# A change to a kernel

A Trainium2 kernel in raw Bass. Each change is traced through the code before it is run; then its result is given, and at the end why.

## The inputs

From the reference program:

~~~python
D_MODEL = 1024
BATCH = 1
SEQ = 256
DEPTH = 2
DEC_BATCH = 8
DEC_SEQ = 1
PAST_LEN = 2048
PAGE_SIZE = 128
HD_A = 64
H_A = D_MODEL // HD_A
D_A = H_A * HD_A
W_LORA = 64
A_LORA = 64
G_LORA = 128
A_COLS = 3 * D_A + W_LORA + A_LORA + G_LORA
RWKV_GN_EPS = 6.4e-4
HD_B = 128
H_B = D_MODEL // HD_B
D_B = H_B * HD_B
CONV_W = 4
GDN_CHUNK = 64
B_COLS = 4 * D_B + 2 * H_B
IN_COLS = A_COLS + B_COLS + 2 * D_MODEL
D_FF = 2816
N_SUB = 3
FFN_RES = 0.5
RMS_EPS = 1e-6
kernel_name = 'hybrid_rwkv7_gdn_macaron_decoder_step'
_drawn_inputs = setup_inputs
def setup_inputs(seed: int = 0) -> dict:
    key = jax.random.key(seed)
    ks = jax.random.split(key, 40)
    f32 = jnp.float32
    def nrm(k, shape, s):
        return jax.random.normal(k, shape, f32) * s
    def uni(k, shape, lo, hi):
        return jax.random.uniform(k, shape, f32, minval=lo, maxval=hi)
    return {
        'x_prompt': nrm(ks[0], (BATCH, SEQ, D_MODEL), 1.0),
        'x_sample': nrm(ks[1], (DEC_BATCH, DEC_SEQ, D_MODEL), 1.0),
        'c_prompt': nrm(ks[2], (BATCH, D_MODEL), 1.0),
        'c_sample': nrm(ks[3], (DEC_BATCH, D_MODEL), 1.0),
        'state_rwkv_shift': nrm(ks[4], (DEPTH, DEC_BATCH, A_COLS), 1.0),
        'state_rwkv_wkv': nrm(ks[5], (DEPTH, DEC_BATCH, H_A, HD_A, HD_A), 0.1),
        'state_gdn_conv': nrm(ks[6], (DEPTH, DEC_BATCH, CONV_W - 1, 3 * D_B), 0.5),
        'state_gdn_ssm': nrm(ks[7], (DEPTH, DEC_BATCH, H_B, HD_B, HD_B), 0.05),
        'w_ada': nrm(ks[8], (DEPTH, D_MODEL, 3 * N_SUB * D_MODEL), 0.5 * D_MODEL ** -0.5),
        'b_ada': nrm(ks[9], (DEPTH, 3 * N_SUB * D_MODEL), 0.02),
        'norm_pre': 1.0 + nrm(ks[10], (DEPTH, N_SUB, D_MODEL), 0.1),
        'norm_post': 1.0 + nrm(ks[11], (DEPTH, N_SUB, D_MODEL), 0.1),
        'ffn_up': nrm(ks[12], (DEPTH, 2, D_MODEL, 2 * D_FF), D_MODEL ** -0.5),
        'ffn_down': nrm(ks[13], (DEPTH, 2, D_FF, D_MODEL), D_FF ** -0.5),
        'w_in': nrm(ks[14], (DEPTH, D_MODEL, IN_COLS), D_MODEL ** -0.5),
        'w_out': nrm(ks[15], (DEPTH, D_MODEL, D_MODEL), D_MODEL ** -0.5),
        'rwkv_mu': uni(ks[16], (DEPTH, A_COLS), 0.0, 1.0),
        'rwkv_w0': uni(ks[17], (DEPTH, D_A), -6.0, -1.0),
        'rwkv_w2': nrm(ks[18], (DEPTH, W_LORA, D_A), 0.5 * W_LORA ** -0.5),
        'rwkv_a0': nrm(ks[19], (DEPTH, D_A), 0.1),
        'rwkv_a2': nrm(ks[20], (DEPTH, A_LORA, D_A), A_LORA ** -0.5),
        'rwkv_g2': nrm(ks[21], (DEPTH, G_LORA, D_A), G_LORA ** -0.5),
        'rwkv_k_k': 0.85 + nrm(ks[22], (DEPTH, D_A), 0.05),
        'rwkv_k_a': 1.0 + nrm(ks[23], (DEPTH, D_A), 0.05),
        'rwkv_r_k': nrm(ks[24], (DEPTH, H_A, HD_A), 0.1),
        'rwkv_ln_w': 1.0 + nrm(ks[25], (DEPTH, D_A), 0.1),
        'rwkv_ln_b': nrm(ks[26], (DEPTH, D_A), 0.02),
        'gdn_conv': nrm(ks[27], (DEPTH, CONV_W, 3 * D_B), CONV_W ** -0.5),
        'gdn_a_log': jnp.log(uni(ks[28], (DEPTH, H_B), 1.0, 16.0)),
        'gdn_dt_bias': jnp.log(jnp.expm1(uni(ks[29], (DEPTH, H_B), 0.001, 0.1))),
        'gdn_norm_w': 1.0 + nrm(ks[30], (DEPTH, HD_B), 0.1),
    }
def setup_inputs(seed=0):
    import zlib
    import numpy as np
    out = dict(_drawn_inputs(seed))
    spreads = {}
    factors = {'rwkv_ln_b': 8.0}
    for name, (base, spread) in spreads.items():
        noise = np.random.default_rng([zlib.crc32(name.encode()), seed]).standard_normal(out[name].shape)
        drawn = base * np.exp(spread * noise) if base else spread * noise
        out[name] = __import__('jax').numpy.asarray(drawn.astype(out[name].dtype))
    for name, factor in factors.items():
        out[name] = (out[name] * factor).astype(out[name].dtype)
    return out
~~~

## The kernel

This version passes the check below. Parts that the changes do not touch are left out, as marked.

~~~python
import itertools
from contextlib import ExitStack
import concourse.bass as bass
from concourse import mybir
F32, F32R = mybir.dt.float32, mybir.dt.float32r
ALU = mybir.AluOpType
ACT = mybir.ActivationFunctionType
AX_X = mybir.AxisListType.X
P = 128
DEPTH, D = 2, 1024
NT = D // P
NPR, NS = 256, 8
T = NPR + NS
# ... lines 14 to 89 left out
def edge_pieces(l, sub):
    return EDGE if (l, sub) in ((0, 0), (0, 1), (0, 2), (1, 0)) else 0
def weight_plan():
# ... lines 93 to 96 left out
    def edge(l, sub):
        if edge_pieces(l, sub):
            edges.append(len(plan))
        plan.extend(units(edge_pieces(l, sub)))
# ... lines 101 to 119 left out
def ring_slots(plan, in_mixing, edges):
    ended, count = [-1] * RING, [0] * RING
    slot, before, nth_load = ([0] * len(plan) for _ in range(3))
# ... lines 123 to 137 left out
def build(nc, I, O):
    ctx = ExitStack()
    with ctx:
# ... lines 141 to 154 left out
        mean_all = sb("mean_all", P)
# ... lines 156 to 161 left out
        carry = sb("carry", T)
# ... lines 163 to 291 left out
        banks = [ctx.enter_context(nc.psum_tensor(f"bank{n}", [P, 512], F32)) for n in range(8)]
# ... lines 293 to 366 left out
        gc_sp = signal("gc_sp")
# ... lines 368 to 447 left out
        def pair_cols(both, n, w, side, u=None):
# ... lines 449 to 572 left out
        slot, before, nth_load = ring_slots(plan, in_mixing, edges)
# ... lines 574 to 601 left out
        with nc.Block() as block:
            @block.sync
            def _(sp):
# ... lines 605 to 609 left out
            def _(pool):
# ... lines 611 to 623 left out
                pool.memset(mean_all[:, :], 1.0 / D).then_inc(pool_done.sem, pool_done.one())
# ... lines 625 to 627 left out
                pool.memset(carry[:, :], 1.0).then_inc(pool_chain.sem, pool_chain.one())
                pool.wait_ge(pool_chain.sem, pool_chain.all())
                pool.memset(carry[:, 0:NPR].rearrange("p (c t) -> p c t", t=C)[:, :, 0:1], 0.0).then_inc(pool_chain.sem, pool_chain.one())
                pool.wait_ge(pool_chain.sem, pool_chain.all())
                pool.memset(carry[:, NPR:T], 0.0).then_inc(pool_chain.sem, pool_chain.one())
# ... lines 633 to 649 left out
            def _(pe):
# ... lines 651 to 662 left out
            def _(dve):
# ... lines 664 to 679 left out
            def _(sp):
# ... lines 681 to 708 left out
                                         (O["sample_rwkv_shift"][m, 4:8].rearrange("b (j f) -> (b j) f", f=P), 104, 2),
                                         (O["prompt_gdn_conv"][m, 0].rearrange("i (j f) -> (i j) f", f=P), 72, 3)):
                        sp.dma_start(dst, last[0:rows, n, :]).then_inc(side_out.sem, side_out.one())
                    for n in range(2):
                        for b in range(4):
                            sp.dma_start(O["sample_gdn_conv"][m, 4 * n + b, 2].rearrange("(j f) -> j f", f=P),
                                         last[24 * b:24 * b + 24, 4 + n, :]).then_inc(side_out.sem, side_out.one())
                ends_layer = 0
                lora_layer = 0
                for n in sorted(range(len(plan)), key=lambda n: before[n]):
                    if lora_layer < DEPTH and before[n] >= where[(lora_layer, "down0", 3 * NT - 1)]:
                        sp.wait_ge(lin_done.sem, done((lora_layer, "down0", 3 * NT - 1)))
                        for name, rows in (("w2", HALVES[0]), ("a2", HALVES[1])):
                            sp.dma_start(lora_w2a2[rows, :], I["rwkv_" + name][lora_layer]).then_inc(lora_in.sem, lora_in.one())
                        lora_layer += 1
                    if ends_layer < DEPTH and before[n] >= where[(ends_layer, *TILES[LAST_AT + 2])]:
                        ends(ends_layer)
                        ends_layer += 1
                    load(n)
            for l in range(DEPTH):
                @block.tensor
                def _(pe):
                    def mm(out, lhsT, rhs, start=True, stop=True):
                        return pe.matmul(out, lhsT, rhs, start=start, stop=stop)
                    def weights(key):
                        m, n = split_no[key], where[key]
                        kt, cols = tile_size(*key[1:])
                        pe.wait_ge(lo_ready.sem, lo_ready.nth(m + 1))
                        return (w_hi[:, m % HI, 0:kt * cols].rearrange("p (k n) -> p k n", k=kt),
                                ring_r[:, slot[n], 0:kt * cols].rearrange("p (k n) -> p k n", k=kt))
                    def linear(out, key, x_hi, x_lo, start=True, stop=True):
                        hi, lo = weights((l, *key))
                        kt = tile_size(*key)[0]
                        for k in range(kt):
                            mm(out, hi[:, k, :], x_hi[:, k, :], start and k == 0, False)
                            mm(out, hi[:, k, :], x_lo[:, k, :], False, False)
                            i = mm(out, lo[:, k, :], x_hi[:, k, :], False, stop and k == kt - 1)
                        i.then_inc(lin_done.sem, lin_done.one())
                    def enter(outs, keys, x_hi):
                        both = [weights((l, *key)) for key in keys]
                        for k in range(NT):
                            pe.wait_ge(h_ready.sem, h_ready.next(pe))
                            for out, (hi, lo) in zip(outs, both):
                                mm(out, hi[:, k, :], x_hi[:, k, :], k == 0, False)
                                mm(out, hi[:, k, :], h_lo[:, k, :], False, False)
                                i = mm(out, lo[:, k, :], x_hi[:, k, :], False, k == NT - 1)
                                if k == NT - 1:
                                    i.then_inc(lin_done.sem, lin_done.one())
                    def ada_piece():
                        b, u = divmod(next(pe_piece), ADA_UNITS + 1)
                        if u == ADA_UNITS:
                            pe.wait_ge(ada_evicted.sem, ada_evicted.nth(b + 1))
                            for g in range(2):
                                i = mm(banks[7][:, 256 + 2 * NROW * g:256 + 2 * NROW * (g + 1)], ada_rows[:, g * P:(g + 1) * P], sel[:, :])
                            i.then_inc(ada_sum.sem, ada_sum.one())
                            return
                        n = where[(ada[b][0], "ada", ADA_UNITS * ada[b][1] + u)]
                        if u == 0 and b:
                            pe.wait_ge(ada_taken.sem, ada_taken.nth(b))
                        loaded(pe, n)
                        w = ring[:, slot[n], :].rearrange("p (k a g n) -> p k g a n", k=2, a=2, g=2)
                        for g in range(4):
                            i = mm(banks[7][32 * g:32 * g + 32, 0:ADA_N // 2], c32[:, 2 * u + g % 2, :], w[:, g % 2, g // 2],
                                   u == 0, u == ADA_UNITS - 1)
                        i.then_inc(lin_done.sem, lin_done.one())
                    def ada_pieces(n):
                        for _ in range(n):
                            ada_piece()
                    def parameters():
                        pe.wait_ge(rows_in.sem, rows_in.next(pe, 17))
                        for g, rows in enumerate((120, 83, 96)):
                            pe.transpose(banks[4][:, g * P:g * P + rows], prow[0:rows, g, :], ident[0:rows, 0:rows])
                        for n in range(2):
                            pe.transpose(banks[5][:, n * 104:(n + 1) * 104], strow[0:104, n, :], ident[0:104, 0:104])
                        for n in range(6):
                            out = banks[5][:, 208 + n * 96:304 + n * 96] if n < 3 else banks[6][:, (n - 3) * 96:(n - 2) * 96]
                            tr = pe.transpose(out, strow[0:96, 2 + n, :], ident[0:96, 0:96])
                        tr.then_inc(tr_done.sem, tr_done.one())
                    def mean_square(buf=h):
                        for k in range(NT):
# ... lines 789 to 794 stand in the diff
                        for t in range(FT):
                            if t == 0:
                                enter([banks[2 * g][:, 0:T] for g in range(2)], [(f"up{i_ffn}", g) for g in range(2)], hi_ffn)
                            for g in range(2 if t else 0):
                                if t >= 2:
                                    read = gate_taken if g == 0 else hid_ready
                                    pe.wait_ge(read.sem, read.at(i_ffn * FT + t - 1))
                                linear(banks[2 * g + t % 2][:, 0:T], (f"up{i_ffn}", 2 * t + g), hi_ffn, h_lo)
                            ada_pieces(ffn_pieces(l, i_ffn, t))
                            if i_ffn == 1 and t % 2 and t // 2 < H_B:
                                n = t // 2
                                rows, e = slice(32 * (n % 4), 32 * (n % 4) + NS), n // 4
                                if n:
                                    pe.wait_ge(s2_done.sem, s2_done.at(n))
                                else:
                                    pe.wait_ge(vnx_ready.sem, vnx_ready.next(pe))
                                for g in range(2):
                                    i = mm(banks[4 + g][:, :], krow[rows, e, :], vnx[rows, e, 4 * g:4 * g + 4, :].rearrange("p b v -> p (b v)"))
                                i.then_inc(s2_pe.sem, s2_pe.one())
                            if i_ffn == 1 and l + 1 < DEPTH and t == 2 * H_B + 1:
                                pe.wait_ge(s2_done.sem, s2_done.at(H_B))
                                parameters()
                        pe.wait_ge(hid_ready.sem, hid_ready.at((i_ffn + 1) * FT))
                        base = 0 if i_ffn == 0 else out_base[1]
                        for o in range(NT):
                            if o >= 4:
                                pe.wait_ge(out_taken.sem, out_taken.at(base + o - 3))
                            for n, (k0, kt) in enumerate(DOWN):
                                linear(banks[o % 4][:, 0:T], (f"down{i_ffn}", 3 * o + n), hid_hi[:, k0:k0 + kt],
                                       hid_lo[:, k0:k0 + kt], n == 0, n == 2)
                            if i_ffn == 0:
                                ada_pieces(ffn_pieces(l, 0, FT + o))
                        pe.wait_ge(out_taken.sem, out_taken.at(base + 5))
                        mean_square()
                        edge_begins(2 * i_ffn)
                    out_base = (0, NT + PROJ + NT)
                    if l == 0:
                        pe.wait_ge(sel_ready.sem, sel_ready.next(pe))
                        pe.wait_ge(pool_done.sem, pool_done.nth(2))
                        pe.wait_ge(c_ready.sem, c_ready.next(pe))
                        ada_pieces(ADA_UNITS)
                        mean_square()
                        ada_pieces(1 + ADA_UNITS)
                        parameters()
# ... lines 839 to 846 stand in the diff
                            if k == 0:
                                pe.wait_ge(out_taken.sem, out_taken.at(NT))
                                enter([banks[g][:, 0:T] for g in range(2)], TILES[0:2], hi_in)
                            return
                        elif k - 2 < A_TILES:
                            pe.wait_ge(shifted.sem, shifted.at(k - 1))
                        else:
                            pe.wait_ge(out_taken.sem, out_taken.at(NT + k - 1))
                        linear(banks[k % 2][0:tile_size(*TILES[k])[1], 0:T], TILES[k], hi_in, h_lo)
                    def loras(s):
                        if s == 0:
                            pe.wait_ge(lora_x.sem, lora_x.next(pe))
                            pe.wait_ge(lora_in.sem, lora_in.nth(2 * (l + 1)))
                            pe.wait_ge(gate_in.sem, gate_in.next(pe))
                        for j in (2 * s, 2 * s + 1):
                            for g, half in enumerate(HALVES):
                                if s:
                                    pe.wait_ge(lora_taken.sem, lora_taken.at(2 * (j - 2) + g + 1))
                                mm(banks[2 + 2 * (j % 2) + g][:, 0:T], lora_w2a2[half, j * P:(j + 1) * P], pa[half, 24, :]).then_inc(lora_done.sem, lora_done.one())
                    def prep(j, s):
                        if s == 1:
                            pe.wait_ge(kksq.sem, kksq.at(j + 1))
                            if j:
                                pe.wait_ge(bon_taken.sem, bon_taken.at(j))
                            mm(banks[6][:, 0:NPR], ones_half[:, :], sq_t).then_inc(kkss.sem, kkss.one())
                        if s == 3:
                            pe.wait_ge(ops_ready.sem, ops_ready.at(j + 1))
                            mm(banks[6][:, 0:NPR], ones_half[:, :], rkk).then_inc(bonss.sem, bonss.one())
                            if j:
                                pe.wait_ge(prod_act.sem, prod_act.at(j))
                                pe.wait_ge(prod_dve.sem, prod_dve.at(j))
                            else:
                                pe.wait_ge(lora_taken.sem, lora_taken.at(2 * NT))
                            for c in range(NC):
                                t0, t1 = c * C, (c + 1) * C
                                for hf in HALVES:
                                    r_k = pa[hf, j:j + NT + 1:NT, t0:t1]
                                    mm(banks[4][hf, 2 * t0:2 * t1].rearrange("p (a t) -> p a t", a=2), b_f[hf, t0:t1], r_k)
                                    mm(banks[5][hf, 2 * t0:2 * t1].rearrange("p (a t) -> p a t", a=2), kd_f[hf, t0:t1], r_k)
                                    mm(banks[3][hf, t0:t1], pa[hf, 2 * NT + j, t0:t1], ident64[hf, :])
                                    mm(banks[3][hf, 256 + t0:256 + t1], kd_f[hf, t0:t1], ident64[hf, :])
                                    i = mm(banks[2][hf, t0:t1], b_f[hf, t0:t1], ident64[hf, :])
                            i.then_inc(prod_done.sem, prod_done.one())
                    def rwkv_seq(c, s):
                        t0, t1 = c * C, (c + 1) * C
                        m_old = m_st[c % 2]
                        if s == 0:
                            if c:
                                pe.wait_ge(m_ready.sem, m_ready.at(c))
                            else:
                                pe.wait_ge(inv_c.sem, inv_c.at(2))
                                pe.wait_ge(inv_t.sem, inv_t.at(4))
                            for j in range(NT):
                                u = j * NC + c
                                for hf in HALVES:
                                    out = banks[2][hf, j * C:(j + 1) * C]
                                    if c:
                                        mm(out, pa[hf, NT + j, t0:t1], m_old[hf, j, :], True, False)
                                    i = mm(out, prod_k[hf, u, C:2 * C], pa[hf, 2 * NT + j, t0:t1], c == 0, True)
                            i.then_inc(ws_done.sem, ws_done.one())
                        if s == 1:
                            pe.wait_ge(ws_taken.sem, ws_taken.at(c + 1))
                            for j in range(NT):
                                for hf in HALVES:
                                    i = mm(banks[3][hf, j * C:(j + 1) * C], prod_b[hf, j * NC + c, C:2 * C], ws_a[hf, j, :])
                            i.then_inc(us_done.sem, us_done.one())
                        if s == 2:
                            pe.wait_ge(us_taken.sem, us_taken.at(c + 1))
                            for j in range(NT):
                                u = j * NC + c
                                for hf in HALVES:
                                    out = banks[4][hf, j * C:(j + 1) * C]
                                    mm(out, btok[hf, u, :], us_a[hf, j, :], True, False)
                                    i = mm(out, ktok[hf, u, :], pa[hf, 2 * NT + j, t0:t1], False, True)
                            i.then_inc(m_done.sem, m_done.one())
                            if c:
                                pe.wait_ge(y_taken.sem, y_taken.at(c))
                            for j in range(NT):
                                u = j * NC + c
                                for hf in HALVES:
# ... lines 927 to 1099 left out
                        i.then_inc(gw_pe.sem, gw_pe.one())
                    w_of((1, 3), (2, 3))
                    for c in range(NC):
                        if c == 1:
                            pe.wait_ge(sg_taken.sem, sg_taken.at(1))
                        if c == 2:
                            pe.wait_ge(qk_taken.sem, qk_taken.at(1))
                        for m in range(4):
                            for hf in HALVES:
                                i = mm(banks[(4, 5, 6, 1)[c]][hf, m * P:(m + 1) * P], g_lt[hf, NC * m + c, :], g_bv(hf, m, c))
                        i.then_inc(gw_pe.sem, gw_pe.one())
                    if l == 0:
                        pe.wait_ge(ada_taken.sem, ada_taken.nth(ADA_MIX + ADA_FFN - 4))
                    else:
                        pe.wait_ge(ada_taken.sem, ada_taken.nth(len(ada)))
                    w_of((2,), (7, 0))
                    def attend(c):
                        vn = [[g_vn[hf, m, :] if c else g_bv(hf, m, 0) for m in range(4)] for hf in HALVES]
                        for m in range(4):
                            for hd, hf in enumerate(HALVES):
                                i = mm(banks[5 + hd][:, m * P:(m + 1) * P], g_kd(hf, m, c), vn[hd][m])
                        i.then_inc(gc_sp.sem, gc_sp.one())
                        if c:
                            pe.wait_ge(gc_yc.sem, gc_yc.at(c))
                        y_c = [[banks[b][:, m * C:(m + 1) * C] for m in range(4)] for b in Y_BANKS]
                        for hd in range(2 if c else 0):
                            for m in range(4):
                                mm(y_c[hd][m], g_states[(c - 1) % 2][:, 4 * hd + m, :], qk[:, 4 * hd + m, 3 + c * C:3 + (c + 1) * C], m == 0, False)
                        for m in range(4):
                            for hd, hf in enumerate(HALVES):
                                i = mm(y_c[hd][m], vn[hd][m], g_at[hf, NC * m + c, :], c == 0, c == 0 or m == 3)
                        i.then_inc(gc_y.sem, gc_y.one())
                    def sample_rows():
                        pe.wait_ge(zeroed.sem, zeroed.next(pe))
                        for n in range(H_B):
                            g, e = n % 4, n // 4
                            rows = slice(32 * g, 32 * g + NS)
                            mm(banks[3][rows, e * P:(e + 1) * P], qk[:, 16 + n, 259:267], ident[:, :])
                            i = mm(banks[3][rows, 256 + e * P:256 + (e + 1) * P], qk[:, 8 + n, 259:267], ident[:, :])
                        i.then_inc(sp_tr.sem, sp_tr.one())
                    def sample_reads(n):
                        g, e = n % 4, n // 4
                        pe.wait_ge(gs_in[n % 3].sem, gs_in[n % 3].next(pe))
                        for b in range(NS):
                            i = mm(banks[2][32 * g:32 * g + 2 * NS, e * P:(e + 1) * P], z_both[:, n * NS + b, :, :].rearrange("p w c -> p (w c)"),
                                   gs_seen[n % 3][:, b, :], b == 0, b == NS - 1)
                        i.then_inc(sp_pe.sem, sp_pe.one())
                    def post_sum(c):
                        pe.wait_ge(post_sq.sem, post_sq.at(c + 1))
                        if c == 0:
                            pe.wait_ge(sp_rows.sem, sp_rows.at(1))
                        elif c < NC:
                            pe.wait_ge(post_rs.sem, post_rs.at(c))
                        square = post_t[c][1]
                        bank = banks[3 if c < NC else 0][:, 0:512 if c < NC else 64]
                        mm(bank, ones_all[:, :], square.rearrange("p n t -> p (n t)")).then_inc(post_ss.sem, post_ss.one())
                    pe.wait_ge(gu_dve.sem, gu_dve.at(2))
                    attend(0)
                    sample_rows()
                    for c in range(1, NC):
                        first, *others = ((0, 1), (2, 3, 4), (5, 6, 7))[c - 1]
                        sample_reads(first)
                        post_sum(c - 1)
                        for n in others:
                            sample_reads(n)
                        pe.wait_ge(gw_act.sem, gw_act.at(2))
                        pe.wait_ge(gc_s.sem, gc_s.at(c))
                        for m in range(4):
                            for hd, hf in enumerate(HALVES):
                                n = 4 * hd + m
                                i = mm(banks[0][hf, m * P:(m + 1) * P], wt[:, c, n, :], g_states[(c - 1) % 2][:, n, :])
                        i.then_inc(gc_ws.sem, gc_ws.one())
                        pe.wait_ge(gc_vn.sem, gc_vn.at(c))
                        attend(c)
                    pe.wait_ge(yr_ready.sem, yr_ready.next(pe))
                    for e in range(2):
                        i = mm(banks[2][:, 4 * NS * e:4 * NS * (e + 1)], yrow[:, e, :], ysel[:, :])
                    i.then_inc(yr_pe.sem, yr_pe.one())
                    post_sum(NC - 1)
                    samples(10)
# ... lines 1180 to 1185 stand in the diff
                        if o >= 4:
                            pe.wait_ge(out_taken.sem, out_taken.at(base + o - 3))
                        linear(banks[o % 4][:, 0:T], ("out", o), hi_out, h_lo)
# ... lines 1189 to 1195 stand in the diff
                    def row_load(dst, src):
                        act.dma_start(dst, src).then_inc(rows_in.sem, rows_in.one())
                    def tiles(ap):
                        return ap.rearrange("(j f) -> j f", f=P)
                    def load_parameters(m):
                        row_load(prow[0:72, 0, :], tiles(I["b_ada"][m]))
                        row_load(prow[72:96, 0, :], I["norm_pre"][m].rearrange("s (j f) -> (s j) f", f=P))
                        row_load(prow[96:120, 0, :], I["norm_post"][m].rearrange("s (j f) -> (s j) f", f=P))
                        row_load(prow[0:26, 1, :], tiles(I["rwkv_mu"][m]))
                        for n, name in enumerate(("w0", "a0", "k_k", "k_a")):
                            row_load(prow[26 + 8 * n:34 + 8 * n, 1, :], tiles(I["rwkv_" + name][m]))
                        row_load(prow[58:66, 1, :], I["rwkv_r_k"][m].rearrange("(j g) d -> j (g d)", g=2))
                        for n, name in enumerate(("ln_w", "ln_b")):
                            row_load(prow[66 + 8 * n:74 + 8 * n, 1, :], tiles(I["rwkv_" + name][m]))
                        row_load(prow[82:83, 1, :], tiles(I["gdn_norm_w"][m]))
                        row_load(prow[0:96, 2, :], I["gdn_conv"][m].rearrange("i (j f) -> (i j) f", f=P))
                        row_load(adt[0:8, 0:1], I["gdn_a_log"][m].rearrange("(h a) -> h a", a=1))
                        row_load(adt[0:8, 1:2], I["gdn_dt_bias"][m].rearrange("(h a) -> h a", a=1))
                        row_load(strow[0:104, 0:2, :],
                                 I["state_rwkv_shift"][m].rearrange("(n b) (j f) -> (b j) n f", n=2, f=P))
                        row_load(strow[0:96, 2:8, :],
                                 I["state_gdn_conv"][m].rearrange("b i (j f) -> (b i j) f", f=P).rearrange("(n q) f -> q n f", n=6))
                        act.dma_start(O["sample_gdn_conv"][m, :, 0:2, :], I["state_gdn_conv"][m, :, 1:3, :]).then_inc(st_out.sem, st_out.one())
                    def ada_piece():
                        b, u = divmod(next(act_piece), ADA_UNITS + 1)
                        if u == ADA_UNITS - 1:
                            act.wait_ge(lin_done.sem, done((ada[b][0], "ada", ADA_UNITS * ada[b][1] + u)))
                            act.copy(ada_rows[:, :], banks[7][:, 0:ADA_N // 2]).then_inc(ada_evicted.sem, ada_evicted.one())
                            act.wait_ge(ada_evicted.sem, ada_evicted.all())
                        elif u == ADA_UNITS:
                            act.wait_ge(ada_sum.sem, ada_sum.nth(b + 1))
                            act.copy(modv[:, 4 * ada[b][1]:4 * ada[b][1] + 4, :],
                                     banks[7][:, 256:256 + 4 * NROW].rearrange("p (m r) -> p m r", m=4)).then_inc(ada_taken.sem, ada_taken.one())
                            act.wait_ge(ada_taken.sem, ada_taken.all())
                    def ada_pieces(n):
                        for _ in range(n):
                            ada_piece()
                    def rsqrt(out, ss, scale, eps):
                        act.activation(out, ss, ACT.Ln, bias=epsc[:, eps:eps + 1], scale=scale).then_inc(act_chain.sem, act_chain.one())
                        act.wait_ge(act_chain.sem, act_chain.all())
                        return act.activation(out, out, ACT.Exp, scale=-0.5)
                    def square_input(start=False, m=None):
                        for j in range(NT):
                            if j == 0 or not start:
                                act.wait_ge(x_ready.sem, x_ready.next(act))
                            act.activation(h[:, j, :], xT[:, j, :], ACT.Square).then_inc(sq_ready.sem, sq_ready.one())
                            if m and j == 6:
                                ada_pieces(edge_pieces(*m))
                        if start:
                            ada_pieces(ADA_UNITS)
                        normalise()
                    def enter(sub, hi):
                        for j in range(NT):
                            act.wait_ge(scaled.sem, scaled.next(act))
                            act.activation(hi[:, j, 0:NPR], h[:, j, 0:NPR], ACT.Identity,
                                           bias=modv[:, 3 * NT * sub + j, 0:1]).then_inc(cut_ready.sem, cut_ready.one())
                    def normalise():
                        act.wait_ge(ss_done.sem, ss_done.next(act))
                        rsqrt(rs[:, :], banks[0][:, 0:T], 1.0, 0).then_inc(rs_ready.sem, rs_ready.one())
                        act.wait_ge(rs_ready.sem, rs_ready.all())
                    def leave(o, bank, key, sub, square, scale=1.0):
                        act.wait_ge(lin_done.sem, done((l, *key)))
                        act.activation(square, bank[:, 0:T], ACT.Square, scale=scale).then_inc(sq_ready.sem, sq_ready.one())
                        act.activation(y[:, o, 0:NPR], bank[:, 0:NPR], ACT.Copy, scale=mod_g[:, NT * sub + o, 0:1])
                        act.copy(y[:, o, NPR:T], bank[:, NPR:T]).then_inc(out_taken.sem, out_taken.one())
                    def ffn(i_ffn):
                        enter(2 * i_ffn, hi_ffn)
                        act.preload_act_table_set(SILU_TANH)
                        for t in range(FT):
                            if t:
                                ada_pieces(ffn_pieces(l, i_ffn, t - 1))
                            for g in range(2):
                                ahead(act, high, (l, f"up{i_ffn}", 2 * t + g))
                            act.wait_ge(lin_done.sem, done((l, f"up{i_ffn}", 2 * t)))
                            if t >= 2:
                                act.wait_ge(hid_ready.sem, hid_ready.at(i_ffn * FT + t - 1))
                            act.activation(silu_g[:, t % 2, :], banks[t % 2][:, 0:T], ACT.Silu).then_inc(gate_taken.sem, gate_taken.one())
                            act.wait_ge(gate_taken.sem, gate_taken.all())
                            if i_ffn == 1:
                                state_piece(t)
# ... lines 1276 to 1401 left out
                    def ends_out():
                        act.wait_ge(ends_tr.sem, ends_tr.next(act))
                        act.wait_ge(mo_taken.sem, mo_taken.at(1))
                        for n, (_, count) in enumerate(LAST):
# ... lines 1406 to 1669 left out
                def _(dve):
# ... lines 1671 to 1807 left out
                    def prep(j, s):
                        r, k, v = (pa[:, NT * n + j, 0:NPR] for n in range(3))
                        if s == 0:
# ... lines 1811 to 1814 left out
                            dve.tensor_tensor_scan(gc_i, carry[:, 0:NPR], sw[j], 0.0, ALU.mult, ALU.add).then_inc(scanned.sem, scanned.one())
# ... lines 1816 to 1879 left out
                    def rows(s):
                        row = [r[0:8, :] for r in g_row]
                        if s == 0:
# ... lines 1883 to 1888 left out
                            settle(dve.tensor_tensor_scan(row[0], carry[0:8, :], row[5], 0.0, ALU.mult, ALU.add))
# ... lines 1890 to 2160 left out
            def _(pe):
# ... lines 2162 to 2170 left out
            def _(act):
# ... lines 2172 to 2195 left out
def kernel(**inputs):
# ... lines 2197 to 2209 left out
    return tuple(r.results[0][f"out_{name}"] for name, _ in _OUTS)
~~~

## The check

Each version is built for the chip and then run in the instruction-level simulator with its race detector on. The run must end, and the outputs must be finite and agree with the reference within bounds. A version can fail by a data race, a semaphore race, a deadlock, NaN or inf, wrong values, a read of memory that it has not written, or a refusal by the build. The simulator fills memory that was never written with NaN and refuses most reads of bytes that still belong to an earlier tile.

## Change 1, to the kernel above

~~~diff
--- before.py
+++ after.py
@@ -789,6 +789,9 @@
                             pe.wait_ge(sq_ready.sem, sq_ready.next(pe))
                             i = mm(banks[0][:, 0:T], mean_all[:, :], buf[:, k, :], k == 0, k == NT - 1)
                         i.then_inc(ss_done.sem, ss_done.one())
+                    def keep_warm(n):
+                        for _ in range(n):
+                            mm(banks[5][:, 0:T], mean_all[:, :], carry[:, :])
                     def edge_begins(sub):
                         ada_pieces(edge_pieces(l, sub))
                     def ffn(i_ffn):
@@ -839,8 +842,12 @@
                         ada_pieces((ADA_FIRST - 1) * (ADA_UNITS + 1) - ADA_UNITS)
                     else:
                         mean_square()
+                        keep_warm(6)
                     ffn(0)
+                    if not edge_pieces(l, 0):
+                        keep_warm(6)
                     mean_square()
+                    keep_warm(6)
                     def dense(t):
                         k = t
                         if k < 2:
@@ -1180,6 +1187,7 @@
                     samples(11)
                     post_sum(NC)
                     samples(12)
+                    keep_warm(6)
                     pe.wait_ge(merged.sem, merged.at(NC + 1))
                     base = NT + PROJ
                     for o in range(NT):
@@ -1189,7 +1197,10 @@
                     pe.wait_ge(out_taken.sem, out_taken.at(base + 5))
                     mean_square(buf=sq_out)
                     edge_begins(1)
+                    if not edge_pieces(l, 1):
+                        keep_warm(6)
                     mean_square()
+                    keep_warm(6)
                     ffn(1)
                 @block.scalar
                 def _(act):
~~~

### Trace

1. The diff, hunk by hunk.
 - Hunk 1 adds `keep_warm(n)`: n matmuls into `banks[5][:, 0:T]`, stationary `mean_all`, moving `carry`, with no wait and no increment.
 - Hunk 2 calls it after layer 1's opening `mean_square()`, after `ffn(0)` where `edge_pieces(l, 0)` is 0, and after the next `mean_square()`.
 - Hunk 3 calls it after `samples(12)`, before the `merged` wait.
 - Hunk 4 calls it after `edge_begins(1)` where that edge is 0, and after the following `mean_square()`.
 No semaphore, shape or allocation changes.

2. Are the operands legal? `mean_all` is [128, 128]; `carry` is [128, 264], since T = 256 + 8. The output is 264 fp32 columns, 1056 bytes, inside one 2 KiB bank. Both names come from `sb(...)` with no dtype argument, and `mean_all` already feeds the PE. `start` and `stop` default to True, so nothing accumulates. Legal on the printed lines.

3. Which calls run? `edge_pieces` is `EDGE` for (0,0), (0,1), (0,2) and (1,0). Taking `EDGE` as nonzero, the conditional call after `ffn(0)` never runs, and the one after `edge_begins(1)` runs at l = 1 only. The first call reached is in layer 0, after the `mean_square()` that follows `ffn(0)`.

4. Is `carry` written before that read? Pool writes it three times, each incrementing `pool_chain`, after the `mean_all` memset increments `pool_done`. The PE's printed wait is `pool_done.nth(2)`; it does not name `pool_chain`. An indirect order through `lo_ready` or through vector-engine work is possible: the PE passes many `weights` waits in `ffn(0)`. Pool's later lines are left out, so this stays open. In time the memsets are long past, so NaN is unlikely.

5. Does layer 0's first call overwrite live data in bank 5? `parameters()` put transposes in columns 0 to 495 of it, ending in `tr_done`. The pre-norm columns in bank 4 are needed before `scaled` and hence before `ffn(0)`; the state columns in bank 5 might be drained elsewhere. Those readers are left out. The layer 1 opening call has the same question after the `parameters()` at t = 17 of layer 0's `ffn(1)`. Five tiles and the whole down projection follow if FT is 2816/128 = 22, giving time but no printed semaphore.

6. Does the call near `ffn(1)` collide with `mm(banks[4 + g]...)` at t = 1? Both writers are the PE, and the Trainium skill (TensorE page) states that matmuls start and complete in program order. The s2 product has `start=True` and overwrites. That later pair closes. `mean_square` uses bank 0, a different bank from 5, so its reader does not collide with these writes.

7. What does hunk 3 overwrite? `attend(c)` writes `banks[5 + hd][:, m * P:(m + 1) * P]`, so hd = 0 fills all of bank 5 with the state update, then `gc_sp` is incremented for its consumer. For c = 0, the next write of bank 5 is in `attend(1)`, preceded by `pe.wait_ge(gc_s.sem, gc_s.at(1))` and `gc_vn.at(1)`. For c = 1, `gc_s.at(2)` guards `attend(2)`; for c = 2, `gc_s.at(3)` guards `attend(3)`. After the last `attend(3)`, is there a fourth wait?

8. The PE goes on with `yr_ready`, then `post_sum(3)` waiting on `post_sq.at(4)` and `post_rs`-free, `samples(10)`, `samples(11)`, `post_sum(4)` waiting on `post_sq.at(5)`, `samples(12)`, then `keep_warm(6)`. Correction: `post_sum(3)` does wait on `post_rs.at(3)`, since 0 < 3 < NC = 4. These waits concern outputs y and their squares, not the state product. No printed wait is `gc_s.at(4)`. `merged.at(NC + 1)` comes after the new writes.

9. Could the y-side waits imply the state read? Only if the consumer of `gc_sp` drained bank 5 before the instruction behind `post_sq.at(5)`, on an ordered chain. Those vector and scalar lines and `samples` are left out. The final state is needed only as an output, so nothing printed forces it early. The Trainium skill's PSUM page says a TensorE write and another engine's access to one bank and quadrant at once collide, even at different columns. `keep_warm` covers all four quadrants.

10. Weighing. Operands, accumulation and the `ffn(1)` neighbours close. Three orders lack a printed wait: `carry` against Pool, the parameter transposes against their drain, and the last state product in bank 5 against its reader. The last is the strongest, because each earlier reuse has a `gc_s` guard and the new one has none. All point to an unordered access; hidden chains could still close them. The forecast is a data race on bank 5.

Verdict before the run: it fails with a data race (chance of passing: 35 in 100).

### Result

The version failed with a data race.

~~~text
PsumBankConflict: PSUM bank conflict (core 0): DVE READ(bank5) and the earlier PE WRITE(bank5) both use PSUM bank 5, partitions 0-31, and nothing orders them: the earlier instruction is PE instruction #5764 and engine DVE is only synchronized with PE instructions through #5758.
Prior Instruction I-7783 :  PE Matmult out=[dt.float32@bank5_set:[[512, 128], [1, 264]]] in=[dt.float32@carry_set:[[264, 128], [1, 264]], dt.float32@mean_all_set:[[128, 128], [1, 128]]] start_tensor_calc=True stop_tensor_calc=True tile_size=(128, 128) tile_position=(0, 0) 
Current Instruction I-13835 : DVE TensorTensor wait:S[gc_sp]>=4 out=[dt.float32@big_set+3168:[[15384, 128], [1, 512]]] in=[dt.float32@big_set+3168:[[15384, 128], [1, 512]], dt.float32@bank5_set:[[512, 128], [1, 512]]] op=AluOpType.add 
~~~

## Trying a fix

Steps 7 to 10 found it: in `keep_warm`, PE #5764 writes `bank5`, while the DVE add waiting for `gc_sp` >= 4 is synchronized only through #5758. Bank 1 avoids that reader at every call; hunk 3's call moves behind `merged`, ahead of the projection's bank reuse.

~~~diff
--- before.py
+++ after.py
@@ -792,5 +792,5 @@
                     def keep_warm(n):
                         for _ in range(n):
-                            mm(banks[5][:, 0:T], mean_all[:, :], carry[:, :])
+                            mm(banks[1][:, 0:T], mean_all[:, :], carry[:, :])
                     def edge_begins(sub):
                         ada_pieces(edge_pieces(l, sub))
@@ -1188,6 +1188,6 @@
                     post_sum(NC)
                     samples(12)
+                    pe.wait_ge(merged.sem, merged.at(NC + 1))
                     keep_warm(6)
-                    pe.wait_ge(merged.sem, merged.at(NC + 1))
                     base = NT + PROJ
                     for o in range(NT):
~~~

After each eight-tile projection, the last `sq_ready` follows tile 5's `out_taken`, so bank 1 is drained before the other calls. Behind `merged`, the output projection reuses bank 1 with only `lo_ready` waits more. No count or space changes. The remaining risks are a left-out `samples` reader of bank 1 and the order of `carry` behind Pool; the printed order makes a pass likely. Chance of passing: 86 in 100.

The patched version passed the check.

The run confirms bank 1 and the later call together; neither edit was run alone, and the patched version was not run on a chip. The patch cures the fault: no filler write reaches bank 5. It gives up the six matmuls before the `merged` wait, so they no longer fill it. That bank 1 has no late `samples` reader was a guess at left-out lines.

## Why change 1 failed

The rule is the checker's: two engines may not use one PSUM bank and the same partitions with nothing ordering them. The write falls after the last product of a loop whose `gc_s` guards cover only the earlier ones.

Before the change no filler stood there, and the next printed PE write of bank 5 is the s2 product of `ffn(1)`, behind `merged.at(NC + 1)` and the output projection. What `merged` covers is left out.

A chip would be harmed: the DVE add can read filler instead of the state product. The PSUM page also says simultaneous access to one bank and quadrant raises `PSUM_COLLISION` and mostly gives readers wrong data.

The trace in hindsight. Steps 7 to 9 decided it: the three `gc_s` guards, the missing fourth, and bank 5. The gap of six instructions fits the six matmuls of the call after `samples(12)`; that call is likely, since the message does not name it.

Step 5 is false in "Five tiles": `parameters()` runs at t = 17 after that tile's matmuls, and 18 to 21 are four.

Steps 4, 5 and 9 rested on left-out lines. The patched version still reads `carry`, so its checker run met no unordered read there; that doubt closes for the check only. The bank 5 transposes are no longer touched by the filler. Whether the bank 5 version would fail at the layer 1 opening call was not run.

To carry over. When filler matmuls are added to a PSUM bank that is reused, find the last product written there and require an order after its reader before the filler; guards inside the loop cover only earlier trips.
